# A change to a kernel

A Trainium2 kernel in Tile. Each change is traced through the code before it is run; then its result is given, and at the end why.

## The inputs

From the reference program:

~~~python
D_MODEL = 1024
BATCH = 1
SEQ = 2048
DEPTH = 1
HEAD_DIM = 64
DIL_PAIRS = ((128, 1), (512, 4), (2048, 16))
DIL_HEADS_PER_GROUP = 4
DIL_HEADS = DIL_HEADS_PER_GROUP * len(DIL_PAIRS)
DIL_WIDTH = DIL_HEADS * HEAD_DIM
DIL_OUT_WIDTH = DIL_HEADS_PER_GROUP * HEAD_DIM
SWA_WINDOW = 128
SWA_Q_HEADS = 8
SWA_KV_HEADS = 2
SWA_Q_WIDTH = SWA_Q_HEADS * HEAD_DIM
SWA_KV_WIDTH = SWA_KV_HEADS * HEAD_DIM
ROPE_THETA = 500000.0
ROPE_DIM = HEAD_DIM // 4
D_FF = 4 * D_MODEL
BLOCK = 128
EPS = 1e-6
NEG = -1e30
IN_SIZES = (DIL_WIDTH, DIL_WIDTH, DIL_WIDTH, SWA_Q_WIDTH, SWA_KV_WIDTH, SWA_KV_WIDTH, D_MODEL, D_MODEL)
IN_WIDTH = sum(IN_SIZES)
kernel_name = "hybrid_dilated_swa_sink_gated_block"
_drawn_inputs = setup_inputs
def setup_inputs(seed: int = 0) -> dict:
    key = jax.random.key(seed)
    ks = jax.random.split(key, 16)
    f32 = jnp.float32
    def w(k, shape, fan_in):
        return jax.random.normal(k, shape, f32) * (fan_in ** -0.5)
    def gain(k, shape):
        return 1.0 + 0.02 * jax.random.normal(k, shape, f32)
    x = jax.random.normal(ks[0], (BATCH, SEQ, D_MODEL), f32)
    offset = jax.random.randint(ks[1], (BATCH, 1), 0, 1024, dtype=jnp.int32)
    positions = (offset + jnp.arange(SEQ, dtype=jnp.int32)[None, :]).astype(jnp.int32)
    return {
        "x": x,
        "positions": positions,
        "ln1_g": gain(ks[2], (DEPTH, D_MODEL)),
        "w_in": w(ks[3], (DEPTH, D_MODEL, IN_WIDTH), D_MODEL),
        "q_norm_a": gain(ks[4], (DEPTH, HEAD_DIM)),
        "k_norm_a": gain(ks[5], (DEPTH, HEAD_DIM)),
        "q_norm_b": gain(ks[6], (DEPTH, HEAD_DIM)),
        "k_norm_b": gain(ks[7], (DEPTH, HEAD_DIM)),
        "sinks": 0.5 * jax.random.normal(ks[8], (DEPTH, SWA_Q_HEADS), f32),
        "w_branch_a": w(ks[9], (DEPTH, DIL_OUT_WIDTH, D_MODEL), DIL_OUT_WIDTH),
        "w_branch_b": w(ks[10], (DEPTH, SWA_Q_WIDTH, D_MODEL), SWA_Q_WIDTH),
        "w_out": w(ks[11], (DEPTH, D_MODEL, D_MODEL), D_MODEL),
        "ln2_g": gain(ks[12], (DEPTH, D_MODEL)),
        "w_up": w(ks[13], (DEPTH, D_MODEL, D_FF), D_MODEL),
        "w_down": w(ks[14], (DEPTH, D_FF, D_MODEL), D_FF),
    }
def setup_inputs(seed=0):
    import zlib
    import numpy as np
    out = dict(_drawn_inputs(seed))
    spreads = {}
    factors = {'ln1_g': 8.0,
     'q_norm_a': 8.0,
     'k_norm_a': 8.0,
     'q_norm_b': 8.0,
     'k_norm_b': 8.0,
     'sinks': 200.0,
     'ln2_g': 9.308}
    for name, (base, spread) in spreads.items():
        noise = np.random.default_rng([zlib.crc32(name.encode()), seed]).standard_normal(out[name].shape)
        drawn = base * np.exp(spread * noise) if base else spread * noise
        out[name] = __import__('jax').numpy.asarray(drawn.astype(out[name].dtype))
    for name, factor in factors.items():
        out[name] = (out[name] * factor).astype(out[name].dtype)
    return out
~~~

## The kernel

This version passes the check below. Parts that the changes do not touch are left out, as marked.

~~~python
import math
import numpy as np
import concourse.bass as bass
import concourse.tile as tile
from concourse import mybir
from concourse.masks import make_identity
F32 = mybir.dt.float32
F32R = mybir.dt.float32r
BF16 = mybir.dt.bfloat16
I32 = mybir.dt.int32
AF = mybir.ActivationFunctionType
ALU = mybir.AluOpType
AX = mybir.AxisListType.X
PSUM = bass.MemoryType.PSUM
DRAM = bass.MemoryType.DRAM
P = 128
D = 1024
S = 2048
KD = D // P
NB = S // P
HD = 64
HALF = 8
DFF = 4096
FC = 256
EPS = 1e-6
NEG = -1e30
QA, KA, VA, QB, KB, GA, GB = 0, 768, 1536, 2304, 2816, 3072, 4096
ROPE_THETA = 500000.0
RIGHT = "right"
def _two_pi_terms(total, bits, n):
    out, rest = [], total
    for _ in range(n - 1):
        e = math.floor(math.log2(abs(rest))) - (bits - 1)
        t = math.floor(rest / 2.0 ** e) * 2.0 ** e
        out.append(t)
        rest -= t
    out.append(float(np.float32(rest)))
    return out
def hybrid_layer(tc, x, positions, ln1_g, w_in, q_norm_a, k_norm_a, q_norm_b, k_norm_b, sinks,
# ... lines 40 to 43 left out
    w_in, w_branch_a, w_branch_b = w_in[0], w_branch_a[0], w_branch_b[0]
    w_out, w_up, w_down = w_out[0], w_up[0], w_down[0]
    const = tc.alloc_tile_pool(name="const", bufs=1)
    rawp = tc.alloc_tile_pool(name="rawp", bufs=3)
    wap = tc.alloc_tile_pool(name="wap", bufs=16)
    hTp = tc.alloc_tile_pool(name="hTp", bufs=1)
    att = tc.alloc_tile_pool(name="att", bufs=1, side=RIGHT)
    psp = tc.alloc_tile_pool(name="psp", bufs=8, space=PSUM)
    dram = tc.alloc_tile_pool(name="scratch", bufs=1, space=DRAM)
    def raw(name):
        return rawp.tile([P, D], F32, tag="raw", name=name)
    def bank(name):
        return psp.tile([P, 512], F32, tag="ps", name=name)
    def T(name, dtype=F32):
        return att.tile([P, 512], dtype, tag="T", bufs=11, name=name)
    def split(hi, lo, src, eng=None):
        nc.scalar.copy(hi, src)
        (eng or nc.vector).tensor_tensor(lo, src, hi, op=ALU.subtract)
    def mm3(out, lhs, rhs, first, last):
        nc.tensor.matmul(out, lhs[0], rhs[0], start=first, stop=False)
        nc.tensor.matmul(out, lhs[0], rhs[1], start=False, stop=False)
        nc.tensor.matmul(out, lhs[1], rhs[0], start=False, stop=last)
    ident = const.tile([P, P], F32, name="ident")
    make_identity(nc, ident)
    mhalf = const.tile([P, 10], F32, name="mhalf")
    nc.vector.memset(mhalf, -0.5)
    g1T = const.tile([P, KD], F32, name="g1T")
    g2T = const.tile([P, KD], F32, name="g2T")
    sink_b = att.tile([P, 8], F32, name="sink_b")
    gains = att.tile([P, 4, HD], F32, name="gains")
    UW = 264
    hT = hTp.tile([P, KD, S], F32, name="hT")
    hT_dram = dram.tile([P, KD, S], F32, name="hT_dram")
    xin = {}
    def load_x(i):
        xin[i] = raw(f"x{i}")
        nc.sync.dma_start(xin[i], x[i * P:(i + 1) * P, :])
    def rms_scale(src, junk, pool, i, tag):
        ss = pool.tile([P, 1], F32, tag="ss", bufs=2, name=f"ss{tag}{i}")
        nc.scalar.activation(junk, src, AF.Square, scale=1.0 / 32.0, accum_out=ss)
        rs = pool.tile([P, 1], F32, tag="rsx", bufs=2, name=f"rsx{tag}{i}")
        nc.gpsimd.tensor_scalar(ss, ss, EPS, None, op0=ALU.add)
        nc.gpsimd.tensor_tensor(rs, ss, mhalf[:, 0:1], op=ALU.pow)
        return rs
    def hpre(i):
        xt = xin[i]
        junk = att.tile([P, D], BF16, tag="T", bufs=11, name=f"junk{i}")
        rs = rms_scale(xt, junk, att, i, "x")
        nc.vector.tensor_scalar(xt, xt, rs, None, op0=ALU.mult)
    def hpost(i):
        xt = xin.pop(i)
        for half in range(2):
            pt = bank(f"hps{i}_{half}")
            ks = slice(4 * half, 4 * half + 4)
            for j in range(4):
                k = 4 * half + j
                nc.tensor.transpose(pt[:, j * P:(j + 1) * P], xt[:, k * P:(k + 1) * P], ident)
            nc.vector.tensor_tensor(hT[:, ks, i * P:(i + 1) * P], pt.rearrange("p (j t) -> p j t", j=4),
                                    g1T[:, ks].unsqueeze(2).broadcast_to([P, 4, P]), op=ALU.mult)
        nc.sync.dma_start(hT_dram[:, :, i * P:(i + 1) * P], hT[:, :, i * P:(i + 1) * P])
    group_w, group_r = {}, {}
    def wa_tiles(g, k):
        group_w[g, k] = [wap.tile([P, 768], F32R, tag="wa", name=f"wa{e}{g}_{k}") for e in "hl"]
        return group_w[g, k]
    def load_group_w(g, k):
        r = group_r[g, k] = raw(f"rw{g}_{k}")[:, 0:768]
        if g == 3:
            nc.sync.dma_start(r, w_in[k * P:(k + 1) * P, QB:QB + 768])
        else:
            src = w_in[k * P:(k + 1) * P, 0:3 * 768].rearrange("p (a c) -> p a c", a=3)
            nc.sync.dma_start(r.rearrange("p (a c) -> p a c", a=3), src[:, :, 256 * g:256 * g + 256])
    def split_group_w(g, k):
        hi, lo = wa_tiles(g, k)
        split(hi, lo, group_r.pop((g, k)), nc.gpsimd if k % 3 == 1 else nc.vector)
    def load_first_w(k):
        rows = slice(k * P, (k + 1) * P)
        if k in (5, 6):
            r = att.tile([P, 3, UW], F32, tag="um", bufs=2, name=f"rw0_{k}").rearrange("p a b -> p (a b)")[:, 0:768]
            nc.sync.dma_start(r.rearrange("p (a c) -> p a c", a=3),
                              w_in[rows, 0:3 * 768].rearrange("p (a c) -> p a c", a=3)[:, :, 0:256])
            group_r[0, k] = [(r, slice(0, 768))]
            return
        r1, r2 = T(f"rw0a{k}"), T(f"rw0b{k}")[:, 0:256]
        nc.sync.dma_start(r1.rearrange("p (a c) -> p a c", a=2),
                          w_in[rows, 0:2 * 768].rearrange("p (a c) -> p a c", a=2)[:, :, 0:256])
        nc.sync.dma_start(r2, w_in[rows, VA:VA + 256])
        group_r[0, k] = [(r1, slice(0, 512)), (r2, slice(512, 768))]
    def split_first_w(k):
        hi, lo = wa_tiles(0, k)
        for r, cols in group_r.pop((0, k)):
            split(hi[:, cols], lo[:, cols], r, nc.vector if k % 3 == 2 else nc.gpsimd)
    masks = att.tile([P, 2, 3, P], F32, name="masks")
    def make_masks():
        nc.gpsimd.memset(masks, 0.0)
        for j, cmp in enumerate((ALU.is_ge, ALU.is_gt)):
            for e in (0, 2):
                nc.gpsimd.affine_select(out=masks[:, j, e, :], in_=masks[:, j, e, :], compare_op=cmp, fill=NEG,
                                        base=0, pattern=[[1, P]], channel_multiplier=-1)
            nc.gpsimd.affine_select(out=masks[:, j, 1, :], in_=masks[:, j, 1, :], compare_op=ALU.is_ge, fill=NEG,
                                    base=0, pattern=[[-1, P]], channel_multiplier=1)
    cs = att.tile([P, 2, 3, NB, HALF], F32, name="cs")
    pos_rows = T("pos_rows", I32)[0:NB, 0:P]
    pos_i = att.tile([P, 2, NB], I32, name="pos_i")
    rope = {}
    def rope_positions():
        tmp, nf = rope[0] = T("rope"), T("ropen")[:, 0:384]
        posf = tmp[:, 0:48].rearrange("p (l n) -> p l n", l=3)
        rowf = nf[0:NB, 0:P]
        nc.vector.tensor_copy(rowf, pos_rows)
        pp = bank("posps")
        nc.tensor.transpose(pp[:, 0:NB], rowf, ident[0:NB, 0:NB])
        nc.vector.tensor_copy(posf[:, 0, :], pp[:, 0:NB])
        nc.vector.tensor_copy(posf[:, 1, :].rearrange("p (r b) -> p b r", b=4),
                              pos_i[:, 0, :].rearrange("p (b r) -> p b r", r=4))
        nc.vector.tensor_copy(posf[:, 2, :], pos_i[:, 1, :])
    def rope_tables():
        inv_freq = np.float32(ROPE_THETA) ** (-np.arange(0, 16, 2, dtype=np.float32) / np.float32(16))
        tmp, nf = rope.pop(0)
        flat = tmp[:, 64:448]
        ang = flat.rearrange("p (n i) -> p n i", i=HALF)
        for i in range(HALF):
            nc.vector.tensor_scalar(ang[:, :, i], tmp[:, 0:48], float(inv_freq[i]), None, op0=ALU.mult)
        ni = T("ropei", I32)[:, 0:384]
        for mult in (8192, 1):
            period = 2.0 * math.pi * mult
            nc.vector.tensor_scalar(nf, flat, 1.0 / period, None, op0=ALU.mult)
            nc.vector.tensor_copy(ni, nf)
            nc.vector.tensor_copy(nf, ni)
            for t in _two_pi_terms(period, 7, 5):
                nc.vector.scalar_tensor_tensor(flat, nf, -t, flat, op0=ALU.mult, op1=ALU.add)
        nc.vector.tensor_scalar(flat, flat, 3.1415925, -3.1415925, op0=ALU.min, op1=ALU.max)
        nc.scalar.activation(cs[:, 1].rearrange("p l n i -> p (l n i)"), flat, AF.Sin)
        nc.vector.tensor_scalar(nf, flat, -1.0, None, op0=ALU.mult)
        nc.vector.tensor_tensor(nf, nf, flat, op=ALU.max)
        nc.vector.tensor_scalar(nf, nf, -1.0, math.pi / 2, op0=ALU.mult, op1=ALU.add)
        nc.scalar.activation(cs[:, 0].rearrange("p l n i -> p (l n i)"), nf, AF.Sin)
    blocks = [(g, n) for g in range(4) for n in range(NB)]
    st = [{} for _ in blocks]
    u_dram = [dram.tile([S, UW], F32, name=f"u_dram{g}") for g in range(3)]
    o_dram = dram.tile([P, 6, S], F32, name="o_dram")
    ring = att.tile([P, 3, 12, P], F32R, name="ring")
    def toks(g, n):
        if g == 1:
            return (n // 4) + 4 * P * (n % 4), 4
        if g == 2:
            return n, 16
        return n * P, 1
    def has_prev(t):
        g, n = blocks[t]
        return {0: n > 0, 1: n % 4 > 0, 2: False, 3: n > 0}[g]
    def key_blocks(t):
        if not has_prev(t):
            return [0]
        return [0, 1] if t % 3 == 0 else [1, 0]
    def a_split(t):
        g, n = blocks[t]
        t0, step = toks(g, n)
        src = hT[:, :, bass.ds(t0, P, step=step)]
        hs = st[t]["hs"] = []
        for q in range(2):
            pair = [att.tile([P, 4, P], F32R, tag="hs", bufs=6, name=f"hs{e}{t}_{q}") for e in "hl"]
            split(pair[0], pair[1], src[:, 4 * q:4 * q + 4, :], nc.gpsimd if q or g == 3 else nc.vector)
            hs += [[p[:, k, :] for p in pair] for k in range(4)]
    def a_project(t):
        g, n = blocks[t]
        s = st[t]
        hs = s.pop("hs")
        psA, psB = s["ps"] = bank(f"psA{g}_{n}"), bank(f"psB{g}_{n}")
        for k in range(KD):
            w = group_w[g, k]
            mm3(psA, hs[k], [w_[:, 0:512] for w_ in w], k == 0, k == KD - 1)
            mm3(psB[:, 0:256], hs[k], [w_[:, 512:768] for w_ in w], k == 0, k == KD - 1)
    def a_stats(t):
        g, n = blocks[t]
        s = st[t]
        psA, psB = s["ps"]
        nv = 128 if g == 3 else 256
        nh = 10 if g == 3 else 8
        sq = T(f"sq{t}").rearrange("p (h d) -> p h d", d=HD)
        ss = att.tile([P, 10], F32, tag="hss", bufs=2, name=f"hss{t}")
        rs = s["rs"] = att.tile([P, 10], F32, tag="hrs", bufs=2, name=f"hrs{t}")
        v = s["v"] = att.tile([P, 256], F32, tag="v", bufs=6, name=f"v{t}")
        nc.scalar.activation(sq.rearrange("p h d -> p (h d)"), psA, AF.Square, scale=0.125)
        nc.vector.tensor_reduce(ss[:, 0:8], sq, axis=AX, op=ALU.add)
        if g == 3:
            sqk = att.tile([P, 2, HD], F32, tag="t2", bufs=1, name=f"sqk{t}")
            nc.scalar.activation(sqk.rearrange("p h d -> p (h d)"), psB[:, 0:P], AF.Square, scale=0.125)
            nc.vector.tensor_reduce(ss[:, 8:10], sqk, axis=AX, op=ALU.add)
        nc.gpsimd.tensor_scalar(ss[:, 0:nh], ss[:, 0:nh], EPS, None, op0=ALU.add)
        nc.gpsimd.tensor_tensor(rs[:, 0:nh], ss[:, 0:nh], mhalf[:, 0:nh], op=ALU.pow)
        nc.scalar.copy(v[:, 0:nv], psB[:, 256 - nv:256])
    def a_norm(t):
        g, n = blocks[t]
        s = st[t]
        psA, psB = s.pop("ps")
        rs = s.pop("rs")
        qn = s["qn"] = att.tile([P, 10, HD], F32, tag="qn", bufs=2, name=f"qn{t}")
        if g == 3:
            nc.vector.tensor_tensor(qn[:, 0:8, :].rearrange("p (j e) d -> p e j d", e=2),
                                    psA.rearrange("p (e j d) -> p e j d", e=2, d=HD),
                                    rs[:, 0:8].rearrange("p (e j) -> p e j", e=2).unsqueeze(3)
                                    .broadcast_to([P, 2, 4, HD]), op=ALU.mult)
            nc.vector.tensor_tensor(qn[:, 8:10, :], psB[:, 0:P].rearrange("p (h d) -> p h d", d=HD),
                                    rs[:, 8:10].unsqueeze(2).broadcast_to([P, 2, HD]), op=ALU.mult)
            nh = 10
            for hs, j in ((slice(0, 8), 2), (slice(8, 10), 3)):
                nc.gpsimd.tensor_tensor(qn[:, hs, :], qn[:, hs, :],
                                        gains[:, j:j + 1, :].broadcast_to([P, hs.stop - hs.start, HD]), op=ALU.mult)
        else:
            nh = 8
            nc.vector.tensor_tensor(qn[:, 0:8, :], psA.rearrange("p (h d) -> p h d", d=HD),
                                    rs[:, 0:8].unsqueeze(2).broadcast_to([P, 8, HD]), op=ALU.mult)
            q4 = qn[:, 0:8, :].rearrange("p (a h) d -> p a h d", a=2)
            nc.gpsimd.tensor_tensor(q4, q4, gains[:, 0:2, :].unsqueeze(2).broadcast_to([P, 2, 4, HD]), op=ALU.mult)
        l = g % 3
        t1 = att.tile([P, 10, 16], F32, tag="t1", bufs=1, name=f"t1{t}")
        t2 = att.tile([P, 10, 16], F32, tag="t2", bufs=1, name=f"t2{t}")
        cos = cs[:, 0, l, n:n + 1, :].unsqueeze(2).broadcast_to([P, nh, 2, HALF])
        sin = cs[:, 1, l, n:n + 1, :].unsqueeze(2).broadcast_to([P, nh, 2, HALF])
        rot = qn[:, 0:nh, 0:16].rearrange("p h (e i) -> p h e i", e=2)
        nc.gpsimd.tensor_tensor(t2[:, 0:nh, :].rearrange("p h (e i) -> p h e i", e=2), rot, sin, op=ALU.mult)
        nc.gpsimd.tensor_tensor(t1[:, 0:nh, :].rearrange("p h (e i) -> p h e i", e=2), rot, cos, op=ALU.mult)
        nc.gpsimd.tensor_tensor(qn[:, 0:nh, 0:8], t1[:, 0:nh, 0:8], t2[:, 0:nh, 8:16], op=ALU.subtract)
        nc.gpsimd.tensor_tensor(qn[:, 0:nh, 8:16], t1[:, 0:nh, 8:16], t2[:, 0:nh, 0:8], op=ALU.add)
    def b_transpose(t):
        g, n = blocks[t]
        qn = st[t].pop("qn")
        o = ring[:, t % 3]
        lo_h, hi_h = slice(0, HD), slice(HD, P)
        ptq = bank(f"ptq{t}").rearrange("p (j t) -> p j t", j=4)
        for j in range(4):
            nc.tensor.transpose(ptq[:, j, :], qn[:, 2 * j:2 * j + 2, :].rearrange("p h d -> p (h d)"), ident)
        if g == 3:
            parts = [(ptq[:, 0:4, :], slice(0, 4), slice(4, 8))]
            ptk = bank(f"ptk{t}").rearrange("p (j t) -> p j t", j=4)
            nc.tensor.transpose(ptk[:, 0, :], qn[:, 8:10, :].rearrange("p h d -> p (h d)"), ident)
            parts.append((ptk[:, 0:1, :], slice(8, 9), slice(9, 10)))
            swap, dst = slice(8, 10), slice(10, 12)
        else:
            parts = [(ptq, bass.ds(0, 4, step=2), bass.ds(1, 4, step=2))]
            swap, dst = slice(0, 4), slice(8, 12)
        for src, ea, eb in parts:
            nc.scalar.copy(o[lo_h, ea, :], src[lo_h])
            nc.scalar.copy(o[hi_h, eb, :], src[hi_h])
            nc.vector.tensor_tensor(o[hi_h, ea, :], src[lo_h], o[lo_h, ea, :], op=ALU.subtract)
            nc.vector.tensor_tensor(o[lo_h, eb, :], src[hi_h], o[hi_h, eb, :], op=ALU.subtract)
        nc.vector.tensor_copy(o[lo_h, dst, :], o[hi_h, swap, :])
        nc.vector.tensor_copy(o[hi_h, dst, :], o[lo_h, swap, :])
    def c_scores(t):
        g, n = blocks[t]
        s = st[t]
        kb = key_blocks(t)
        nk = len(kb) * P
        own = t % 3
        if len(kb) == 1:
            slots, mk = slice(own, own + 1), slice(1, 2)
        elif own == 0:
            slots, mk = bass.ds(0, 2, step=2), slice(1, 3)
        else:
            slots, mk = slice(own - 1, own + 1), slice(0, 2)
        nq = 8 if g == 3 else 4
        mask = masks[:, g // 3, mk, :].rearrange("p a b -> p (a b)")
        mx = att.tile([P, 8], F32, tag="mx", bufs=2, name=f"mx{t}")
        if g == 3:
            nm = att.tile([P, 8], F32, tag="nm", bufs=2, name=f"nm{t}")
            den = att.tile([P, 8], F32, tag="den3", bufs=2, name=f"den{t}")
        else:
            s["u"] = att.tile([P, UW], F32, tag="UT", bufs=4, name=f"ut{t}")
            nm, den = s["u"][:, 256:260], s["u"][:, 260:264]
        s["p"] = []
        for pr in range(nq // 2):
            sp = bank(f"sp{t}_{pr}")
            p = T(f"p{t}_{pr}").rearrange("p (e k) -> p e k", e=2)
            for e in range(2):
                h = 2 * pr + e
                if g == 3:
                    ops = ((h, 8 + h // 4), (h, 10 + h // 4))
                else:
                    ops = ((h, 4 + h), (8 + h, 4 + h))
                for i, (q_, k_) in enumerate(ops):
                    nc.tensor.matmul(sp[:, e * 256:e * 256 + nk], ring[:, own, q_, :], ring[:, slots, k_, :],
                                     start=(i == 0), stop=(i == 1))
            for e in range(2):
                h = 2 * pr + e
                nc.vector.tensor_tensor_reduce(out=p[:, e, 0:nk], in0=sp[:, e * 256:e * 256 + nk],
                                               in1=mask, op0=ALU.add, op1=ALU.max,
                                               scale=1.0, scalar=-3e38, accum_out=mx[:, h:h + 1])
            hs = slice(2 * pr, 2 * pr + 2)
            nc.vector.tensor_scalar(nm[:, hs], mx[:, hs], -0.125, None, op0=ALU.mult)
            if g == 3:
                nc.vector.scalar_tensor_tensor(nm[:, hs], sink_b[:, hs], -1.0, nm[:, hs], op0=ALU.mult, op1=ALU.min)
            for e in range(2):
                h = 2 * pr + e
                nc.scalar.activation(p[:, e, 0:nk], p[:, e, 0:nk], AF.Exp, bias=nm[:, h:h + 1], scale=0.125,
                                     accum_out=den[:, h:h + 1])
                s["p"].append(p[:, e, :])
        if g == 3:
            es = att.tile([P, 8], F32, tag="es", bufs=2, name=f"es{t}")
            nc.vector.tensor_tensor(es, sink_b, nm, op=ALU.add)
            nc.scalar.activation(es, es, AF.Exp)
            s["den"] = den, es
    def d_transpose(t):
        g, n = blocks[t]
        s = st[t]
        if g == 3:
            den, es = s.pop("den")
            nc.vector.tensor_tensor(den, den, es, op=ALU.add)
            s["rec"] = att.tile([P, 8], F32, tag="rec3", bufs=3, name=f"rec{t}")
            nc.vector.reciprocal(s["rec"], den)
        s["pT"] = []
        for q4 in range(2 if g == 3 else 1):
            for kb in range(len(key_blocks(t))):
                pt = bank(f"pt{t}_{q4}_{kb}")
                for h in range(4):
                    nc.tensor.transpose(pt[:, h * P:(h + 1) * P], s["p"][4 * q4 + h][:, kb * P:(kb + 1) * P], ident)
                pT = T(f"pT{t}_{q4}_{kb}")
                if kb == 0 or q4 == 0 and g == 3:
                    nc.scalar.copy(pT, pt)
                else:
                    nc.vector.tensor_copy(pT, pt)
                s["pT"].append(pT)
        s.pop("p")
    def e_values(t):
        g, n = blocks[t]
        s = st[t]
        kb = key_blocks(t)
        pu = bank(f"pu{t}")
        for h in range(8 if g == 3 else 4):
            vc = (h // 4 if g == 3 else h) * HD
            for i, back in enumerate(kb):
                pT = s["pT"][(h // 4) * len(kb) + i]
                nc.tensor.matmul(pu[:, h * HD:(h + 1) * HD], pT[:, (h % 4) * P:(h % 4 + 1) * P],
                                 st[t - back]["v"][:, vc:vc + HD], start=(i == 0), stop=(i == len(kb) - 1))
        s.pop("pT")
        if g == 3:
            o = s["o"] = T(f"o{t}")
            nc.vector.tensor_tensor(o.rearrange("p (h d) -> p h d", d=HD), pu.rearrange("p (h d) -> p h d", d=HD),
                                    s["rec"].unsqueeze(2).broadcast_to([P, 8, HD]), op=ALU.mult)
        else:
            u = s.pop("u")
            nc.scalar.copy(u[:, 0:256], pu[:, 0:256])
            t0, step = toks(g, n)
            if step == 1:
                dst = u_dram[g][t0:t0 + P, :]
            else:
                dst = u_dram[g].rearrange("(p r) w -> r p w", r=step)[t0 % step, t0 // step:t0 // step + P, :]
            nc.sync.dma_start(dst, u)
    def f_outputs(t):
        g, n = blocks[t]
        if g < 3:
            return
        o = st[t].pop("o")
        pr = bank(f"pr{t}")
        for j in range(4):
            nc.tensor.transpose(pr[:, j * P:(j + 1) * P], o[:, j * P:(j + 1) * P], ident)
        oT = T(f"oT{t}")
        nc.scalar.copy(oT, pr)
        nc.sync.dma_start(o_dram[:, 2:6, n * P:(n + 1) * P], oT.rearrange("p (j t) -> p j t", j=4))
    merging = {}
    def merge_load(i):
        u = merging[i] = att.tile([P, 3, UW], F32, tag="um", bufs=2, name=f"um{i}")
        for g in range(3):
            nc.sync.dma_start(u[:, g, :], u_dram[g][i * P:(i + 1) * P, :])
    def merge_weigh(i):
        u = merging[i]
        nm, den = u[:, :, 256:260], u[:, :, 260:264]
        mm = att.tile([P, 4], F32, tag="mm", bufs=2, name=f"mm{i}")
        e = att.tile([P, 3, 4], F32, tag="me", bufs=2, name=f"me{i}")
        nc.vector.tensor_tensor(mm, nm[:, 0, :], nm[:, 1, :], op=ALU.min)
        nc.vector.tensor_tensor(mm, mm, nm[:, 2, :], op=ALU.min)
        nc.vector.tensor_tensor(e, mm.unsqueeze(1).broadcast_to([P, 3, 4]), nm, op=ALU.subtract)
        nc.scalar.activation(e, e, AF.Exp)
        nc.vector.tensor_tensor(den, den, e, op=ALU.mult)
        nc.vector.tensor_tensor(mm, den[:, 0, :], den[:, 1, :], op=ALU.add)
        nc.vector.tensor_tensor(mm, mm, den[:, 2, :], op=ALU.add)
        nc.vector.reciprocal(mm, mm)
        nc.vector.tensor_tensor(e, e, mm.unsqueeze(1).broadcast_to([P, 3, 4]), op=ALU.mult)
        for g in range(3):
            ug = u[:, g, 0:256].rearrange("p (h d) -> p h d", d=HD)
            nc.vector.tensor_tensor(ug, ug, e[:, g, :].unsqueeze(2).broadcast_to([P, 4, HD]), op=ALU.mult)
            if g:
                nc.gpsimd.tensor_tensor(u[:, 0, 0:256], u[:, 0, 0:256], u[:, g, 0:256], op=ALU.add)
    def merge_out(i):
        u = merging.pop(i)
        pm = bank(f"pm{i}")
        for j in range(2):
            nc.tensor.transpose(pm[:, j * P:(j + 1) * P], u[:, 0, j * P:(j + 1) * P], ident)
        oT = T(f"mT{i}")[:, 0:256]
        nc.scalar.copy(oT, pm[:, 0:256])
        nc.sync.dma_start(o_dram[:, 0:2, i * P:(i + 1) * P], oT.rearrange("p (j t) -> p j t", j=2))
    load_x(0)
    nc.sync.dma_start(g1T, ln1_g[0].rearrange("(k p) -> p k", p=P), allow_slow_non_contiguous=True)
    nc.sync.dma_start(pos_rows, positions.rearrange("(b p) -> b p", p=P))
    nc.sync.dma_start(pos_i[:, 0, :].rearrange("p (b r) -> p b r", r=4),
                      positions.rearrange("(b p r) -> p b r", p=P, r=4))
    nc.sync.dma_start(pos_i[:, 1, :], positions.rearrange("(p r) -> p r", r=16))
    for k in range(3):
        load_first_w(k)
    load_x(1)
    hpre(0)
    hpost(0)
    a_split(0)
    rope_positions()
    for k in range(3, KD):
        load_first_w(k)
    load_x(2)
    for j, gn in enumerate((q_norm_a, k_norm_a, q_norm_b, k_norm_b)):
        nc.sync.dma_start(gains[:, j, :], gn[0:1, :].broadcast_to([P, HD]))
    nc.sync.dma_start(sink_b, sinks[0:1, :].broadcast_to([P, 8]))
    nc.sync.dma_start(g2T, ln2_g[0].rearrange("(k p) -> p k", p=P), allow_slow_non_contiguous=True)
    for k in range(3):
        split_first_w(k)
    hpre(1)
    for k in range(3, KD):
        split_first_w(k)
    rope_tables()
    hpre(2)
    make_masks()
    mix_dram = dram.tile([P, KD, S], F32, name="mix_dram")
    w_src = w_in.rearrange("(k p) n -> p k n", p=P)
    wa_src = w_branch_a.rearrange("(i p) n -> p i n", p=P)
    wb_src = w_branch_b.rearrange("(i p) n -> p i n", p=P)
    pools = {}
    hs_, os_, gw, gate = {}, {}, {}, {}
    def A4(name):
        return pools["A"].tile([P, D], F32R, tag="A", bufs=10, name=name)
    def B4(name, dtype=F32R):
        return pools["B"].tile([P, D], dtype, tag="B", bufs=19, name=name)
    def tmp(name, dtype=F32, shape=(P, 512)):
        return pools["A"].tile(list(shape), dtype, tag="tmp", bufs=4, name=name)
    def wslot(name):
        return pools["w"].tile([P, D], F32R, tag="w", bufs=16, name=name)
    def split_raw(name, r, n=D, eng=None):
        hi, lo = wslot(name + "h"), wslot(name + "l")
        split(hi[:, 0:n], lo[:, 0:n], r[:, 0:n], eng)
        return hi, lo
    def halves(name, src, c0, alloc, eng=None):
        r = raw(name + "r")
        nc.sync.dma_start(r.rearrange("p (k t) -> p k t", k=2), src[:, :, c0:c0 + 512])
        hi, lo = alloc(name + "h"), alloc(name + "l")
        split(hi, lo, r, eng)
        return [(hi[:, e * 512:(e + 1) * 512], lo[:, e * 512:(e + 1) * 512]) for e in range(2)]
    def load_hs(c, k2):
        alloc = A4 if c % 2 == 0 or k2 == 0 else B4
        hs_.setdefault(c, []).extend(halves(f"hs{c}_{k2}", hT_dram[:, 2 * k2:2 * k2 + 2, :], 512 * c, alloc))
    def load_os(c, i2):
        os_.setdefault(c, []).extend(halves(f"os{c}_{i2}", o_dram[:, 2 * i2:2 * i2 + 2, :], 512 * c, B4))
    def gate_weights(hf, m):
        cols = slice(m * P, (m + 1) * P)
        res = gw[hf, m] = []
        for a, c0 in enumerate((GA, GB)):
            r = raw(f"rg{hf}_{m}_{a}")
            nc.sync.dma_start(r.rearrange("p (k n) -> p k n", k=KD), w_src[:, :, c0 + m * P:c0 + (m + 1) * P])
            w = split_raw(f"wg{hf}_{m}_{a}", r, eng=nc.gpsimd if a else nc.vector)
            res.append([[w_[:, k * P:(k + 1) * P] for w_ in w] for k in range(KD)])
        r = raw(f"rb{hf}_{m}")
        rv = r[:, 0:6 * P].rearrange("p (i n) -> p i n", i=6)
        nc.sync.dma_start(rv[:, 0:2, :], wa_src[:, :, cols])
        nc.sync.dma_start(rv[:, 2:6, :], wb_src[:, :, cols])
        w = split_raw(f"wb{hf}_{m}", r, 6 * P, eng=nc.gpsimd)
        res.append([[w_[:, i * P:(i + 1) * P] for w_ in w] for i in range(6)])
    def gate_unit(m, c, a):
        pg = bank(f"pg{m}_{c}_{a}")
        w = gw[c // 2, m][a]
        for k in range(KD):
            mm3(pg, w[k], hs_[c][k], k == 0, k == KD - 1)
        sg = gate[m, c, a] = tmp(f"sig{m}_{c}_{a}")
        nc.scalar.activation(sg, pg, AF.Sigmoid)
    def branch_unit(m, c):
        w = gw[c // 2, m][2]
        for a, js in ((0, (0, 1)), (1, (2, 3, 4, 5))):
            pb = bank(f"pb{m}_{c}_{a}")
            for j in js:
                mm3(pb, w[j], os_[c][j], j == js[0], j == js[-1])
            nc.vector.tensor_tensor(gate[m, c, a], gate[m, c, a], pb, op=ALU.mult)
        nc.vector.tensor_tensor(gate[m, c, 0], gate[m, c, 0], gate[m, c, 1], op=ALU.add)
        nc.sync.dma_start(mix_dram[:, m, 512 * c:512 * c + 512], gate[m, c, 0])
    NBL = len(blocks)
    for t in range(NBL + 5):
        if 0 < t < NBL - 1:
            a_split(t + 1)
        if t < NBL:
            a_project(t)
            g, n = blocks[t]
            if n == NB - 1 and g < 3:
                for k in range(3, KD + 3):
                    split_group_w(g + 1, k - 3)
                    if k < KD:
                        load_group_w(g + 1, k)
            if t == 0:
                hpost(1)
                a_split(1)
            a_stats(t)
            if n == NB - 2 and g < 3:
                for k in range(3):
                    load_group_w(g + 1, k)
        if t == NBL:
            hTp.release()
            wap.release()
            pools["w"] = tc.alloc_tile_pool(name="wp", bufs=16)
            pools["A"] = tc.alloc_tile_pool(name="ga", bufs=1)
            for k2 in range(4):
                load_hs(0, k2)
            gate_weights(0, 0)
        if t + 2 < NB:
            hpost(t + 2)
        if 0 <= t - 1 < NBL:
            b_transpose(t - 1)
        if 0 <= t - 2 < NBL:
            c_scores(t - 2)
        if t < NBL:
            a_norm(t)
        if 0 <= t - 4 < NBL:
            e_values(t - 4)
        if 0 <= t - 3 < NBL:
            d_transpose(t - 3)
        if 0 <= t - 5 < NBL:
            f_outputs(t - 5)
        if t + 3 < NB:
            load_x(t + 3)
            hpre(t + 3)
        m = t - (3 * NB + 5)
        if 0 <= m < NB:
            merge_weigh(m)
            merge_out(m)
        if 0 <= m + 1 < NB:
            merge_load(m + 1)
        if t >= NBL + 1:
            if t == NBL + 1:
                gate_weights(0, 1)
            if t < NBL + 5:
                gate_unit((t - NBL - 1) // 2, 0, (t - NBL - 1) % 2)
    att.release()
    pools["B"] = tc.alloc_tile_pool(name="gb", bufs=1, side=RIGHT)
    for i2 in range(3):
# ... lines 579 to 604 left out
    MF = FC // P
    NF = DFF // FC
    x2, h2, hn = {}, {}, {}
    mpool = pools["A"]
    def norm2_pre(i):
        xt = x2[i]
        rs = rms_scale(xt, tmp(f"junky{i}", BF16, (P, D)), mpool, i, "y")
        hn[i] = B4(f"hn{i}", F32)
        nc.vector.tensor_scalar(hn[i], xt, rs, None, op0=ALU.mult)
# ... lines 614 to 627 left out
        for half, pt in enumerate(pts):
# ... lines 629 to 635 left out
    def out_weights(hf):
        res = []
        for k in range(KD):
            r = raw(f"rwo{hf}_{k}")
            nc.sync.dma_start(r, w_out[k * P:(k + 1) * P, :])
            res.append(split_raw(f"wo{hf}_{k}", r, eng=nc.gpsimd if k % 2 else nc.vector))
        return res
# ... lines 643 to 656 left out
    def load_mix(i):
        r = raw(f"rmix{i}")
        nc.sync.dma_start(r.rearrange("p (k t) -> p k t", k=KD), mix_dram[:, :, i * P:(i + 1) * P])
        mx = B4(f"mh{i}"), B4(f"ml{i}")
        split(mx[0], mx[1], r)
        x2[i] = B4(f"x2_{i}", F32)
        nc.sync.dma_start(x2[i], x[i * P:(i + 1) * P, :])
        return mx
    def up_unit(f, c, m, wu, us):
        pu = bank(f"pup{f}_{c}_{m}")
        for k in range(KD):
            mm3(pu, wu[m][k], [h2[c][e][k // 2][:, k % 2, :] for e in range(2)], k == 0, k == KD - 1)
        r = tmp(f"relu{f}_{c}_{m}")
        nc.scalar.activation(r, pu, AF.Relu)
        nc.vector.tensor_tensor(r, r, pu, op=ALU.mult)
        split(us[0][:, m * 512:(m + 1) * 512], us[1][:, m * 512:(m + 1) * 512], r)
    for hf in range(2):
# ... lines 674 to 689 left out
        for f in range(NF):
# ... lines 691 to 700 left out
            for i in range(8 * hf, 8 * hf + 8):
                u = us[i // 4]
                for nh in range(2):
                    ns = slice(nh * 512, (nh + 1) * 512)
                    pd = bank(f"pd{f}_{i}_{nh}")
                    for m in range(MF):
                        t0 = m * 512 + (i % 4) * P
                        mm3(pd, [t[:, t0:t0 + P] for t in u], [t[:, ns] for t in wd[m]], m == 0, m == MF - 1)
                    nc.vector.tensor_tensor(x2[i][:, ns], x2[i][:, ns], pd, op=ALU.add)
                    if f == NF - 1:
                        nc.sync.dma_start(out[i * P:(i + 1) * P, ns], x2[i][:, ns])
    for pool in (pools["B"], pools["A"], pools["w"], dram, psp, rawp, const):
        pool.release()
_INS = ['x', 'positions', 'ln1_g', 'w_in', 'q_norm_a', 'k_norm_a', 'q_norm_b', 'k_norm_b', 'sinks',
        'w_branch_a', 'w_branch_b', 'w_out', 'ln2_g', 'w_up', 'w_down']
def kernel(**inputs):
    import concourse.bacc as bacc
    from concourse.bass_utils import run_bass_kernel_spmd
    nc = bacc.Bacc("TRN2", target_bir_lowering=False, num_devices=1)
    arrays, args = {}, []
    for name in _INS:
        a = np.ascontiguousarray(inputs[name])
        arrays[f"in_{name}_dram"] = a
        args.append(nc.dram_tensor(f"in_{name}_dram", a.shape, mybir.dt.from_np(a.dtype), kind="ExternalInput").ap())
    args.append(nc.dram_tensor("out_0_dram", (1, S, D), F32, kind="ExternalOutput").ap())
    with tile.TileContext(nc) as tc:
        hybrid_layer(tc, *args)
    r = run_bass_kernel_spmd(nc, [arrays], core_ids=[0])
    return r.results[0]["out_0_dram"]
~~~

## The check

Each version is built for the chip and then run in the instruction-level simulator with its race detector on. The run must end, and the outputs must be finite and agree with the reference within bounds. A version can fail by a data race, a semaphore race, a deadlock, NaN or inf, wrong values, a read of memory that it has not written, or a refusal by the build. The simulator fills memory that was never written with NaN and refuses most reads of bytes that still belong to an earlier tile. Tile gives a tile its slot at its first write; tiles of one tag take their slots in the order in which the code first writes them, while other ready work may be reordered; a deadlock over slots is found when the kernel is built.

## Change 1, to the kernel above

~~~diff
--- before.py
+++ after.py
@@ -105,8 +105,14 @@
     def wa_tiles(g, k):
         group_w[g, k] = [wap.tile([P, 768], F32R, tag="wa", name=f"wa{e}{g}_{k}") for e in "hl"]
         return group_w[g, k]
-    def load_group_w(g, k):
-        r = group_r[g, k] = raw(f"rw{g}_{k}")[:, 0:768]
+    def load_group_w(g, k, r=None):
+        if r is not None:
+            pass
+        elif k in (3, 4):
+            r = att.tile([P, 3, UW], F32, tag="um", bufs=2, name=f"rw{g}_{k}").rearrange("p a b -> p (a b)")[:, 0:768]
+        else:
+            r = raw(f"rw{g}_{k}")[:, 0:768]
+        group_r[g, k] = r
         if g == 3:
             nc.sync.dma_start(r, w_in[k * P:(k + 1) * P, QB:QB + 768])
         else:
@@ -114,7 +120,7 @@
             nc.sync.dma_start(r.rearrange("p (a c) -> p a c", a=3), src[:, :, 256 * g:256 * g + 256])
     def split_group_w(g, k):
         hi, lo = wa_tiles(g, k)
-        split(hi, lo, group_r.pop((g, k)), nc.gpsimd if k % 3 == 1 else nc.vector)
+        split(hi, lo, group_r.pop((g, k)), nc.gpsimd if k in (1, 4) else nc.vector)
     def load_first_w(k):
         rows = slice(k * P, (k + 1) * P)
         if k in (5, 6):
@@ -122,6 +128,10 @@
             nc.sync.dma_start(r.rearrange("p (a c) -> p a c", a=3),
                               w_in[rows, 0:3 * 768].rearrange("p (a c) -> p a c", a=3)[:, :, 0:256])
             group_r[0, k] = [(r, slice(0, 768))]
+            return
+        if k in (3, 4):
+            load_group_w(0, k, raw(f"rw0_{k}")[:, 0:768])
+            group_r[0, k] = [(group_r[0, k], slice(0, 768))]
             return
         r1, r2 = T(f"rw0a{k}"), T(f"rw0b{k}")[:, 0:256]
         nc.sync.dma_start(r1.rearrange("p (a c) -> p a c", a=2),
@@ -131,7 +141,7 @@
     def split_first_w(k):
         hi, lo = wa_tiles(0, k)
         for r, cols in group_r.pop((0, k)):
-            split(hi[:, cols], lo[:, cols], r, nc.vector if k % 3 == 2 else nc.gpsimd)
+            split(hi[:, cols], lo[:, cols], r, nc.gpsimd if k in (4, 6) else nc.vector)
     masks = att.tile([P, 2, 3, P], F32, name="masks")
     def make_masks():
         nc.gpsimd.memset(masks, 0.0)
@@ -144,11 +154,9 @@
     cs = att.tile([P, 2, 3, NB, HALF], F32, name="cs")
     pos_rows = T("pos_rows", I32)[0:NB, 0:P]
     pos_i = att.tile([P, 2, NB], I32, name="pos_i")
-    rope = {}
+    posf = att.tile([P, 3, NB], F32, name="posf")
     def rope_positions():
-        tmp, nf = rope[0] = T("rope"), T("ropen")[:, 0:384]
-        posf = tmp[:, 0:48].rearrange("p (l n) -> p l n", l=3)
-        rowf = nf[0:NB, 0:P]
+        rowf = T("rowf")[0:NB, 0:P]
         nc.vector.tensor_copy(rowf, pos_rows)
         pp = bank("posps")
         nc.tensor.transpose(pp[:, 0:NB], rowf, ident[0:NB, 0:NB])
@@ -156,14 +164,16 @@
         nc.vector.tensor_copy(posf[:, 1, :].rearrange("p (r b) -> p b r", b=4),
                               pos_i[:, 0, :].rearrange("p (b r) -> p b r", r=4))
         nc.vector.tensor_copy(posf[:, 2, :], pos_i[:, 1, :])
-    def rope_tables():
+    def rope_tables(ls):
         inv_freq = np.float32(ROPE_THETA) ** (-np.arange(0, 16, 2, dtype=np.float32) / np.float32(16))
-        tmp, nf = rope.pop(0)
-        flat = tmp[:, 64:448]
+        nl = ls.stop - ls.start
+        size = nl * NB * HALF
+        flat, nf = T(f"rope{nl}")[:, 0:size], T(f"ropen{nl}")[:, 0:size]
         ang = flat.rearrange("p (n i) -> p n i", i=HALF)
         for i in range(HALF):
-            nc.vector.tensor_scalar(ang[:, :, i], tmp[:, 0:48], float(inv_freq[i]), None, op0=ALU.mult)
-        ni = T("ropei", I32)[:, 0:384]
+            nc.vector.tensor_scalar(ang[:, :, i], posf[:, ls, :].rearrange("p l n -> p (l n)"), float(inv_freq[i]),
+                                    None, op0=ALU.mult)
+        ni = T(f"ropei{nl}", I32)[:, 0:size]
         for mult in (8192, 1):
             period = 2.0 * math.pi * mult
             nc.vector.tensor_scalar(nf, flat, 1.0 / period, None, op0=ALU.mult)
@@ -172,12 +182,13 @@
             for t in _two_pi_terms(period, 7, 5):
                 nc.vector.scalar_tensor_tensor(flat, nf, -t, flat, op0=ALU.mult, op1=ALU.add)
         nc.vector.tensor_scalar(flat, flat, 3.1415925, -3.1415925, op0=ALU.min, op1=ALU.max)
-        nc.scalar.activation(cs[:, 1].rearrange("p l n i -> p (l n i)"), flat, AF.Sin)
+        nc.scalar.activation(cs[:, 1, ls].rearrange("p l n i -> p (l n i)"), flat, AF.Sin)
         nc.vector.tensor_scalar(nf, flat, -1.0, None, op0=ALU.mult)
         nc.vector.tensor_tensor(nf, nf, flat, op=ALU.max)
         nc.vector.tensor_scalar(nf, nf, -1.0, math.pi / 2, op0=ALU.mult, op1=ALU.add)
-        nc.scalar.activation(cs[:, 0].rearrange("p l n i -> p (l n i)"), nf, AF.Sin)
+        nc.scalar.activation(cs[:, 0, ls].rearrange("p l n i -> p (l n i)"), nf, AF.Sin)
     blocks = [(g, n) for g in range(4) for n in range(NB)]
+    NBL = len(blocks)
     st = [{} for _ in blocks]
     u_dram = [dram.tile([S, UW], F32, name=f"u_dram{g}") for g in range(3)]
     o_dram = dram.tile([P, 6, S], F32, name="o_dram")
@@ -217,11 +228,11 @@
         g, n = blocks[t]
         s = st[t]
         psA, psB = s["ps"]
-        nv = 128 if g == 3 else 256
         nh = 10 if g == 3 else 8
         sq = T(f"sq{t}").rearrange("p (h d) -> p h d", d=HD)
         ss = att.tile([P, 10], F32, tag="hss", bufs=2, name=f"hss{t}")
         rs = s["rs"] = att.tile([P, 10], F32, tag="hrs", bufs=2, name=f"hrs{t}")
+        nv = 128 if g == 3 else 256
         v = s["v"] = att.tile([P, 256], F32, tag="v", bufs=6, name=f"v{t}")
         nc.scalar.activation(sq.rearrange("p h d -> p (h d)"), psA, AF.Square, scale=0.125)
         nc.vector.tensor_reduce(ss[:, 0:8], sq, axis=AX, op=ALU.add)
@@ -345,60 +356,55 @@
     def d_transpose(t):
         g, n = blocks[t]
         s = st[t]
+        nkb = len(key_blocks(t))
+        p = s.pop("p")
         if g == 3:
             den, es = s.pop("den")
             nc.vector.tensor_tensor(den, den, es, op=ALU.add)
-            s["rec"] = att.tile([P, 8], F32, tag="rec3", bufs=3, name=f"rec{t}")
-            nc.vector.reciprocal(s["rec"], den)
+            nc.vector.reciprocal(den, den)
+            for h in range(8):
+                eng = nc.gpsimd if h % 4 == 3 else nc.vector
+                eng.tensor_scalar(p[h][:, 0:nkb * P], p[h][:, 0:nkb * P], den[:, h:h + 1], None, op0=ALU.mult)
         s["pT"] = []
         for q4 in range(2 if g == 3 else 1):
-            for kb in range(len(key_blocks(t))):
+            for kb in range(nkb):
                 pt = bank(f"pt{t}_{q4}_{kb}")
                 for h in range(4):
-                    nc.tensor.transpose(pt[:, h * P:(h + 1) * P], s["p"][4 * q4 + h][:, kb * P:(kb + 1) * P], ident)
+                    nc.tensor.transpose(pt[:, h * P:(h + 1) * P], p[4 * q4 + h][:, kb * P:(kb + 1) * P], ident)
                 pT = T(f"pT{t}_{q4}_{kb}")
                 if kb == 0 or q4 == 0 and g == 3:
                     nc.scalar.copy(pT, pt)
                 else:
                     nc.vector.tensor_copy(pT, pt)
                 s["pT"].append(pT)
-        s.pop("p")
     def e_values(t):
         g, n = blocks[t]
         s = st[t]
         kb = key_blocks(t)
         pu = bank(f"pu{t}")
-        for h in range(8 if g == 3 else 4):
-            vc = (h // 4 if g == 3 else h) * HD
+        pT = s.pop("pT")
+        if g == 3:
             for i, back in enumerate(kb):
-                pT = s["pT"][(h // 4) * len(kb) + i]
-                nc.tensor.matmul(pu[:, h * HD:(h + 1) * HD], pT[:, (h % 4) * P:(h % 4 + 1) * P],
-                                 st[t - back]["v"][:, vc:vc + HD], start=(i == 0), stop=(i == len(kb) - 1))
-        s.pop("pT")
-        if g == 3:
-            o = s["o"] = T(f"o{t}")
-            nc.vector.tensor_tensor(o.rearrange("p (h d) -> p h d", d=HD), pu.rearrange("p (h d) -> p h d", d=HD),
-                                    s["rec"].unsqueeze(2).broadcast_to([P, 8, HD]), op=ALU.mult)
+                for e in range(2):
+                    rows = slice(e * HD, (e + 1) * HD)
+                    nc.tensor.matmul(pu[rows], st[t - back]["v"][:, rows], pT[e * len(kb) + i],
+                                     start=(i == 0), stop=(i == len(kb) - 1))
+            oT = T(f"oT{t}")
+            nc.scalar.copy(oT, pu)
+            nc.sync.dma_start(o_dram[:, 2:6, n * P:(n + 1) * P], oT.rearrange("p (j t) -> p j t", j=4))
+            return
+        for h in range(4):
+            for i, back in enumerate(kb):
+                nc.tensor.matmul(pu[:, h * HD:(h + 1) * HD], pT[i][:, h * P:(h + 1) * P],
+                                 st[t - back]["v"][:, h * HD:(h + 1) * HD], start=(i == 0), stop=(i == len(kb) - 1))
+        u = s.pop("u")
+        nc.scalar.copy(u[:, 0:256], pu[:, 0:256])
+        t0, step = toks(g, n)
+        if step == 1:
+            dst = u_dram[g][t0:t0 + P, :]
         else:
-            u = s.pop("u")
-            nc.scalar.copy(u[:, 0:256], pu[:, 0:256])
-            t0, step = toks(g, n)
-            if step == 1:
-                dst = u_dram[g][t0:t0 + P, :]
-            else:
-                dst = u_dram[g].rearrange("(p r) w -> r p w", r=step)[t0 % step, t0 // step:t0 // step + P, :]
-            nc.sync.dma_start(dst, u)
-    def f_outputs(t):
-        g, n = blocks[t]
-        if g < 3:
-            return
-        o = st[t].pop("o")
-        pr = bank(f"pr{t}")
-        for j in range(4):
-            nc.tensor.transpose(pr[:, j * P:(j + 1) * P], o[:, j * P:(j + 1) * P], ident)
-        oT = T(f"oT{t}")
-        nc.scalar.copy(oT, pr)
-        nc.sync.dma_start(o_dram[:, 2:6, n * P:(n + 1) * P], oT.rearrange("p (j t) -> p j t", j=4))
+            dst = u_dram[g].rearrange("(p r) w -> r p w", r=step)[t0 % step, t0 // step:t0 // step + P, :]
+        nc.sync.dma_start(dst, u)
     merging = {}
     def merge_load(i):
         u = merging[i] = att.tile([P, 3, UW], F32, tag="um", bufs=2, name=f"um{i}")
@@ -432,37 +438,33 @@
         nc.scalar.copy(oT, pm[:, 0:256])
         nc.sync.dma_start(o_dram[:, 0:2, i * P:(i + 1) * P], oT.rearrange("p (j t) -> p j t", j=2))
     load_x(0)
+    hpre(0)
     nc.sync.dma_start(g1T, ln1_g[0].rearrange("(k p) -> p k", p=P), allow_slow_non_contiguous=True)
     nc.sync.dma_start(pos_rows, positions.rearrange("(b p) -> b p", p=P))
     nc.sync.dma_start(pos_i[:, 0, :].rearrange("p (b r) -> p b r", r=4),
                       positions.rearrange("(b p r) -> p b r", p=P, r=4))
     nc.sync.dma_start(pos_i[:, 1, :], positions.rearrange("(p r) -> p r", r=16))
-    for k in range(3):
+    for k in range(KD):
         load_first_w(k)
-    load_x(1)
-    hpre(0)
     hpost(0)
     a_split(0)
     rope_positions()
-    for k in range(3, KD):
-        load_first_w(k)
+    load_x(1)
     load_x(2)
     for j, gn in enumerate((q_norm_a, k_norm_a, q_norm_b, k_norm_b)):
         nc.sync.dma_start(gains[:, j, :], gn[0:1, :].broadcast_to([P, HD]))
     nc.sync.dma_start(sink_b, sinks[0:1, :].broadcast_to([P, 8]))
     nc.sync.dma_start(g2T, ln2_g[0].rearrange("(k p) -> p k", p=P), allow_slow_non_contiguous=True)
-    for k in range(3):
+    for k in range(KD):
         split_first_w(k)
     hpre(1)
-    for k in range(3, KD):
-        split_first_w(k)
-    rope_tables()
+    rope_tables(slice(0, 1))
     hpre(2)
     make_masks()
     mix_dram = dram.tile([P, KD, S], F32, name="mix_dram")
     w_src = w_in.rearrange("(k p) n -> p k n", p=P)
     wa_src = w_branch_a.rearrange("(i p) n -> p i n", p=P)
-    wb_src = w_branch_b.rearrange("(i p) n -> p i n", p=P)
+    wb_src = w_branch_b.rearrange("(e j d) n -> e d j n", e=2, d=HD)
     pools = {}
     hs_, os_, gw, gate = {}, {}, {}, {}
     def A4(name):
@@ -499,7 +501,8 @@
         r = raw(f"rb{hf}_{m}")
         rv = r[:, 0:6 * P].rearrange("p (i n) -> p i n", i=6)
         nc.sync.dma_start(rv[:, 0:2, :], wa_src[:, :, cols])
-        nc.sync.dma_start(rv[:, 2:6, :], wb_src[:, :, cols])
+        for e in range(2):
+            nc.sync.dma_start(rv[e * HD:(e + 1) * HD, 2:6, :], wb_src[e][:, :, cols])
         w = split_raw(f"wb{hf}_{m}", r, 6 * P, eng=nc.gpsimd)
         res.append([[w_[:, i * P:(i + 1) * P] for w_ in w] for i in range(6)])
     def gate_unit(m, c, a):
@@ -518,7 +521,6 @@
             nc.vector.tensor_tensor(gate[m, c, a], gate[m, c, a], pb, op=ALU.mult)
         nc.vector.tensor_tensor(gate[m, c, 0], gate[m, c, 0], gate[m, c, 1], op=ALU.add)
         nc.sync.dma_start(mix_dram[:, m, 512 * c:512 * c + 512], gate[m, c, 0])
-    NBL = len(blocks)
     for t in range(NBL + 5):
         if 0 < t < NBL - 1:
             a_split(t + 1)
@@ -526,16 +528,16 @@
             a_project(t)
             g, n = blocks[t]
             if n == NB - 1 and g < 3:
-                for k in range(3, KD + 3):
-                    split_group_w(g + 1, k - 3)
-                    if k < KD:
-                        load_group_w(g + 1, k)
+                for k in range(KD):
+                    split_group_w(g + 1, k)
+                    if k + 5 < KD:
+                        load_group_w(g + 1, k + 5)
             if t == 0:
                 hpost(1)
                 a_split(1)
             a_stats(t)
             if n == NB - 2 and g < 3:
-                for k in range(3):
+                for k in range(5):
                     load_group_w(g + 1, k)
         if t == NBL:
             hTp.release()
@@ -547,18 +549,20 @@
             gate_weights(0, 0)
         if t + 2 < NB:
             hpost(t + 2)
-        if 0 <= t - 1 < NBL:
+        if 0 <= t - 1 < NBL and t != NBL:
             b_transpose(t - 1)
         if 0 <= t - 2 < NBL:
             c_scores(t - 2)
+        if t == NBL:
+            b_transpose(t - 1)
         if t < NBL:
             a_norm(t)
+        if t == 1:
+            rope_tables(slice(1, 3))
         if 0 <= t - 4 < NBL:
             e_values(t - 4)
         if 0 <= t - 3 < NBL:
             d_transpose(t - 3)
-        if 0 <= t - 5 < NBL:
-            f_outputs(t - 5)
         if t + 3 < NB:
             load_x(t + 3)
             hpre(t + 3)
@@ -723,7 +727,7 @@
         arrays[f"in_{name}_dram"] = a
         args.append(nc.dram_tensor(f"in_{name}_dram", a.shape, mybir.dt.from_np(a.dtype), kind="ExternalInput").ap())
     args.append(nc.dram_tensor("out_0_dram", (1, S, D), F32, kind="ExternalOutput").ap())
-    with tile.TileContext(nc) as tc:
+    with tile.TileContext(nc, schedule_with_timeline_sim=True) as tc:
         hybrid_layer(tc, *args)
     r = run_bass_kernel_spmd(nc, [arrays], core_ids=[0])
     return r.results[0]["out_0_dram"]
~~~

### Trace

1. Hunks in order.
   - `load_group_w(g, k, r=None)`: k = 3, 4 take an "um" slot (bufs=2), the others "raw" (bufs=3). `split_group_w` and `split_first_w` get other engines.
   - `load_first_w`: k = 3, 4 go to raw tiles.
   - `posf` becomes its own att tile. `rope_tables(ls)` works on a slice of l with three T tiles.
   - `NBL` and `nv` only move.
   - `d_transpose`: for g == 3, `den` is inverted in place and p is scaled; tag rec3 disappears.
   - `e_values`: for g == 3 it computes the transposed output directly into `pu[rows]` and stores it. `f_outputs` is gone.
   - Prologue: `hpre(0)` comes earlier, all first weights load together, x1 loads later.
   - `wb_src` layout and its DMA change, giving two DMAs per unit.
   - Main loop: five group loads at n = 14, three at n = 15; at t = 64 `b_transpose` follows `c_scores`; at t = 1 the second rope call.
   - `TileContext(..., schedule_with_timeline_sim=True)`.

2. Raw slots in the prologue. First writes run x0, rw0_3, rw0_4, x1, x2. Can x1 or x2 wait for something behind itself? x1 takes x0's slot, released by the transposes of `hpost(0)`, which need x0, `ident` and rs. x2 needs `split_first_w(3)` or a later release. That split writes fresh wa tiles (16 slots, 8 pairs) and reads only weights. The DMAs that follow x2 in code on the sync queue are gains, sink_b and g2T, and no split reads them. No cycle.

3. T slots in the prologue (11). Order: junk0, pos_rows, rw0a/rw0b for k = 0, 1, 2, 7 (eight), rowf: exactly 11. Next come junk1, rope1, ropen1, ropei1, junk2. junk0 ends with its Square, pos_rows with the copy to `rowf`, the weights with their splits. All releases lie ahead of the takers.

4. um slots. rw0_5 and rw0_6 are freed by their splits. At t = 14, 30, 46, k = 3, 4 take both, freed by splits at t = 15, 31, 47. The first `merge_load` is at m + 1 = 0, so t = 52. At n = 14 raw holds k = 0, 1, 2; x15 was last read by `hpost(15)` at t = 13. At n = 15, `split_group_w(k)` precedes `load_group_w(k + 5)`, so k = 5, 6, 7 take slots freed by 0, 1, 2. wa slots are freed by `a_project` at n = 15, ahead of the splits in code. Closed by that order.

5. First-weight contents. `load_group_w(0, k, raw(...)[:, 0:768])` loads `src[:, :, 0:256]` for q, k, v: 3 × 256 = 768. Then `group_r[0, k]` is rewrapped as `[(…, slice(0, 768))]`, the form that `split_first_w` unpacks.

6. Rope. All three rows of `posf` are written in `rope_positions` before either table call. For `slice(0, 1)`, size = 128, `ang` is [P, 16, 8] and the source is 16 wide. For `slice(1, 3)`, size = 256 and the source is 32 wide. Does any `a_norm` read l = 1 or 2 before t = 1? It uses `l = g % 3`; g = 0 reads l = 0, g = 1 starts at t = 16, and g = 3 returns to l = 0. The Sin writes to `cs` precede every reader.

7. SBUF total, as the margin is thin. att: T 22528, um 6336, masks 3072, cs 3072, ring 18432, hs 12288, v 6144, qn 5120, UT 4224, t1 and t2 1280, gains 1024, pos_i 128, posf 192, sink_b 32, ss and rsx 128, hss and hrs 256, mx, nm, den3, es 256, mm and me 192: 84704. Left side: const 640, raw 12288, wap 49152, hT 65536: 127616. Together 212320, against about 212,800. It fits by about 500 bytes. After t = 64, w 65536 + A 40960 + tmp 8192 = 114688, equal to wap + hT.

8. Scaling of p. `p[h]` is `p[:, e, :]`, of which `0:nkb*P` was written by Exp; only that range is scaled and transposed. `den` (den3, bufs=2): `c_scores(t-2)` allocates while den(t-3) lives, two in all, and the next comes an iteration later. Pointer scalar and tensors are fp32 in SBUF, so GpSimd touches no PSUM. With es added, den is positive: the stabiliser puts either the maximum key or the sink at exponent 0.

9. New value matmul. `pu[rows]` = v[:, rows].T @ pT[e*len(kb)+i]: lhsT [128, 64], rhs [128, 512], output 64 × 512 fp32, one bank. Partitions 0 and 64 are legal column positions. Does the start of e = 1 clear e = 0's running sum? Order with two blocks: (i0, e0), (i0, e1), (i1, e0), (i1, e1). The Trainium skill's PSUM page states that a clearing matmul affects the bank only on the 32-partition quadrants it writes; e = 0 owns quadrants 0–1, e = 1 owns 2–3. Both use K = 128, so no different row tiles share the bank. All of `pu` is written before `nc.scalar.copy(oT, pu)`.

10. Meaning of the layout. pT list index is q4 × nkb + kb, and q4 is heads 4·q4..4·q4+3. KV head is h // 4 = e, whose values sit in v columns 64e. So pu[64e + d, 128j + q] is head 4e + j, dim d. Ring index h equals the head number, since `qn` interleaves (j e) and `b_transpose` sends low halves to 0:4, high halves to 4:8. The weight row is 256e + 64j + d, which `"(e j d) n -> e d j n"` delivers to partition 64e + d, slot 2 + j. The contraction matches. Both DMAs together cover all 128 partitions of `rv[:, 2:6, :]`. With n = 0, len(kb) = 1 and indices 0, 1 are right.

11. T slots in steady state, g = 3. First writes: sq, four p(t-2), oT(t-4), four pT(t-3). Already live: four p(t-3), four pT(t-4). With sq gone, three p fit and the fourth waits for pT(t-4), freed by `e_values(t-4)` on TensorE. Does that need the blocked VectorE? Its pT were copied an iteration earlier, and banks stand at psA, psB, ptq, ptk, four sp = 8. pu needs one back; ptq and ptk are freed by copies that precede `c_scores` in code. It proceeds. Then p 8 + oT 1 leaves two; pT for q4 = 0 takes them, and its transposes free two p tiles for q4 = 1. The old o tile is gone, so pressure falls.

12. t = 64. `c_scores(62)` reads ring slots 1 and 2; `b_transpose(63)` writes slot 0, last read by `c_scores(61)`. Moving it later is harmless, and `c_scores(63)` follows at t = 65. Could the moved transposes block `e_values(60)`? Banks: four sp, ptq, ptk, pu = 7 of 8, with no psA. qn(63) is ready from t = 63. It closes.

13. Removal of `f_outputs`. o_dram columns 2:6 are now written by `e_values`, last at t = 67, before the os loads after `att.release()`. Lines 579 to 604 are left out; no printed line still calls the removed name.

14. `schedule_with_timeline_sim=True`: the Trainium skill does not say what it changes. Dependencies still come from Tile's tracking, so it should reorder only ready work.

15. Weighing. No certain fault was found. The riskiest new access is the two-half accumulation in `pu[rows]`, closed by quadrant separation in step 9. What remains is the fp32 column-offset matmul, the scheduler flag and the T pressure of step 11. The forecast is a pass.

Verdict before the run: it passes the check (chance of passing: 80 in 100).

### Result

The version passed the check.

## Why change 1 passed

A near version deadlocked:

~~~text
DeadlockException: Deadlock detected!
Tile rw0b4_158 (needed by I-160, InstDMACopy from kernel.py::133) is waiting for a slot of tag 'T' of pool 'att' (bufs=11); all of that tag's slots are held by rope_145, ropen_146, rw0a0_103, rw0a1_107, rw0a2_111, rw0a3_153, rw0a4_157, rw0b0_104, rw0b1_108, rw0b2_112, rw0b3_154.
If the tiles on a line above must be live at the same time, raise bufs= for their tag or give some of them another tag.
  line 730, in kernel: with tile.TileContext(nc, linearize=True) as tc:
~~~

From that version to this one (the hunks that bear on the fault; 12 others are left out):

~~~diff
--- before.py
+++ after.py
@@ -106,6 +106,8 @@
         group_w[g, k] = [wap.tile([P, 768], F32R, tag="wa", name=f"wa{e}{g}_{k}") for e in "hl"]
         return group_w[g, k]
-    def load_group_w(g, k):
-        if k in (3, 4):
+    def load_group_w(g, k, r=None):
+        if r is not None:
+            pass
+        elif k in (3, 4):
             r = att.tile([P, 3, UW], F32, tag="um", bufs=2, name=f"rw{g}_{k}").rearrange("p a b -> p (a b)")[:, 0:768]
         else:
@@ -128,4 +130,8 @@
             group_r[0, k] = [(r, slice(0, 768))]
             return
+        if k in (3, 4):
+            load_group_w(0, k, raw(f"rw0_{k}")[:, 0:768])
+            group_r[0, k] = [(group_r[0, k], slice(0, 768))]
+            return
         r1, r2 = T(f"rw0a{k}"), T(f"rw0b{k}")[:, 0:256]
         nc.sync.dma_start(r1.rearrange("p (a c) -> p a c", a=2),
@@ -149,9 +155,7 @@
     pos_rows = T("pos_rows", I32)[0:NB, 0:P]
     pos_i = att.tile([P, 2, NB], I32, name="pos_i")
-    rope = {}
+    posf = att.tile([P, 3, NB], F32, name="posf")
     def rope_positions():
-        tmp, nf = rope[0] = T("rope"), T("ropen")[:, 0:384]
-        posf = tmp[:, 0:48].rearrange("p (l n) -> p l n", l=3)
-        rowf = nf[0:NB, 0:P]
+        rowf = T("rowf")[0:NB, 0:P]
         nc.vector.tensor_copy(rowf, pos_rows)
         pp = bank("posps")
@@ -161,12 +165,14 @@
                               pos_i[:, 0, :].rearrange("p (b r) -> p b r", r=4))
         nc.vector.tensor_copy(posf[:, 2, :], pos_i[:, 1, :])
-    def rope_tables():
+    def rope_tables(ls):
         inv_freq = np.float32(ROPE_THETA) ** (-np.arange(0, 16, 2, dtype=np.float32) / np.float32(16))
-        tmp, nf = rope.pop(0)
-        flat = tmp[:, 64:448]
+        nl = ls.stop - ls.start
+        size = nl * NB * HALF
+        flat, nf = T(f"rope{nl}")[:, 0:size], T(f"ropen{nl}")[:, 0:size]
         ang = flat.rearrange("p (n i) -> p n i", i=HALF)
         for i in range(HALF):
-            nc.vector.tensor_scalar(ang[:, :, i], tmp[:, 0:48], float(inv_freq[i]), None, op0=ALU.mult)
-        ni = T("ropei", I32)[:, 0:384]
+            nc.vector.tensor_scalar(ang[:, :, i], posf[:, ls, :].rearrange("p l n -> p (l n)"), float(inv_freq[i]),
+                                    None, op0=ALU.mult)
+        ni = T(f"ropei{nl}", I32)[:, 0:size]
         for mult in (8192, 1):
             period = 2.0 * math.pi * mult
@@ -442,13 +445,10 @@
                       positions.rearrange("(b p r) -> p b r", p=P, r=4))
     nc.sync.dma_start(pos_i[:, 1, :], positions.rearrange("(p r) -> p r", r=16))
-    for k in range(3):
+    for k in range(KD):
         load_first_w(k)
-    load_x(1)
-    hpre(0)
     hpost(0)
     a_split(0)
     rope_positions()
-    for k in range(3, KD):
-        load_first_w(k)
+    load_x(1)
     load_x(2)
     for j, gn in enumerate((q_norm_a, k_norm_a, q_norm_b, k_norm_b)):
@@ -728,5 +728,5 @@
         args.append(nc.dram_tensor(f"in_{name}_dram", a.shape, mybir.dt.from_np(a.dtype), kind="ExternalInput").ap())
     args.append(nc.dram_tensor("out_0_dram", (1, S, D), F32, kind="ExternalOutput").ap())
-    with tile.TileContext(nc, linearize=True) as tc:
+    with tile.TileContext(nc, schedule_with_timeline_sim=True) as tc:
         hybrid_layer(tc, *args)
     r = run_bass_kernel_spmd(nc, [arrays], core_ids=[0])
~~~

The place nearest to breaking is the T tag (bufs=11) in the prologue.

In the near version `rope_positions` and `load_first_w(3)`, `load_first_w(4)` stand before every `split_first_w`. `rope` and `ropen` stay live until `rope_tables()`. That makes 2 + 6 (k = 0, 1, 2) + 2 + 2 = 12 tiles, and the message names the twelfth: `rw0b4` waits while the other eleven are held. The splits that would free slots come later in code, and `linearize=True` likely kept them there.

The starting kernel has the same order and passes with plain `TileContext(nc)`, so reordering of ready work likely protected it.

The passing version cures the count itself. k = 3, 4 load into `raw(f"rw0_{k}")`, `posf` is its own tile, and `T(f"rope{nl}")` is first written after the splits. What remains is junk0, pos_rows, eight weight tiles and rowf: exactly 11.

The raw tag still leans on reordering. `load_x(2)` needs a slot that `split_first_w(3)`, later in code, frees. The flag `linearize=True` is gone; this version under it is not run.

The rule, from the message and the check: a tile takes its slot at first write, and one tag's first writes keep code order.

On a chip. No chip run of this version is shown, and a pass in the simulator leaves that open.

The trace in hindsight. Step 3 holds: its eleven tiles fit the eleven slots even if none is released early, whereas the near version already holds eleven when `rw0b4` needs a twelfth. Step 2 correctly found that x2 depends on a later split.

Step 7 is false in "A 40960 + tmp 8192 = 114688, equal to wap + hT". The printed `norm2_pre` passes `mpool`, which is `pools["A"]`, to `rms_scale`, adding ss and rsx there: 4 tiles, 128 bytes at the step's own 32-byte padding. The pool sum is 114816, and the margin 128 bytes smaller than in step 7. It still fits.

Step 11 misses one T tile: from t = 53 `merge_out` first writes `mT` after the pT tiles, when p 4, pT 4 and oT 1 leave two slots, so it fits too.

The pass settles the doubts of steps 9 and 14 for the simulator only. Step 13 rests partly on left-out lines, step 14 on a guess about the flag.

To carry over. When prologue loads are reordered around a shared tag, count the tiles of that tag still held at each first write in code order, and check whether the scheduler may still move a later release ahead.
